# A change to a kernel

A Trainium2 kernel in raw Bass for eight cores. Each change is traced through the code before it is run; then its result is given, and at the end why.

## The inputs

From the reference program:

~~~python
D_MODEL = 1024
BATCH = 4
SEQ = 4096
DEPTH = 1
N_MEM = 256
CONV_WIDTH = D_MODEL
CONV_K = 3
POOL_WINDOWS = (2, 4, 8, 16)
POOL_GROUPS = len(POOL_WINDOWS)
POOL_WIDTH = D_MODEL
POOL_GROUP_DIM = POOL_WIDTH // POOL_GROUPS
X_HEADS = 4
X_HEAD_DIM = D_MODEL // X_HEADS
X_WIDTH = X_HEADS * X_HEAD_DIM
N_BRANCH = 3
D_FF = ((8 * D_MODEL // 3 + 255) // 256) * 256
EPS = 1e-6
IN_SPLITS = (CONV_WIDTH, CONV_WIDTH, CONV_WIDTH, POOL_WIDTH, X_WIDTH, D_MODEL, D_MODEL, D_MODEL)
D_IN = sum(IN_SPLITS)
kernel_name = "hybrid_gated_conv_pool_memxattn_block"
def setup_inputs(seed: int = 0) -> dict:
    key = jax.random.key(seed)
    ks = jax.random.split(key, 20)
    f32 = jnp.float32
    L = DEPTH
    def nrm(k, shape, fan_in):
        return jax.random.normal(k, shape, f32) * (fan_in ** -0.5)
    def gain(k, shape):
        return 1.0 + 0.05 * jax.random.normal(k, shape, f32)
    return {
        "x": jax.random.normal(ks[0], (BATCH, SEQ, D_MODEL), f32),
        "mem": jax.random.normal(ks[1], (BATCH, N_MEM, D_MODEL), f32),
        "norm_mix": gain(ks[2], (L, D_MODEL)),
        "w_in": nrm(ks[3], (L, D_MODEL, D_IN), D_MODEL),
        "conv_w": nrm(ks[4], (L, CONV_K, CONV_WIDTH), CONV_K),
        "w_conv_out": nrm(ks[5], (L, CONV_WIDTH, D_MODEL), CONV_WIDTH),
        "w_pool": nrm(ks[6], (L, POOL_GROUPS, POOL_GROUP_DIM, POOL_GROUP_DIM), POOL_GROUP_DIM),
        "pool_scale": gain(ks[7], (L, POOL_WIDTH)),
        "norm_mem": gain(ks[8], (L, D_MODEL)),
        "w_kv": nrm(ks[9], (L, D_MODEL, 2 * X_WIDTH), D_MODEL),
        "w_xattn_out": nrm(ks[10], (L, X_WIDTH, D_MODEL), X_WIDTH),
        "w_out": nrm(ks[11], (L, D_MODEL, D_MODEL), D_MODEL),
        "norm_ffn": gain(ks[12], (L, D_MODEL)),
        "w_gate": nrm(ks[13], (L, D_MODEL, D_FF), D_MODEL),
        "w_up": nrm(ks[14], (L, D_MODEL, D_FF), D_MODEL),
        "w_down": nrm(ks[15], (L, D_FF, D_MODEL), D_FF),
        "norm_final": gain(ks[16], (D_MODEL,)),
    }
~~~

## The kernel

This version passes the check below. Parts that the changes do not touch are left out, as marked.

~~~python
import numpy as np
import concourse.bass as bass
import concourse.mybir as mybir
from concourse.bass_utils import run_bass_kernel_spmd
F32 = mybir.dt.float32
BF16 = mybir.dt.bfloat16
AF = mybir.ActivationFunctionType
ALU = mybir.AluOpType
AX = mybir.AxisListType
P = 128
D = 1024
KC = 8
# ... lines 13 to 18 left out
NT = TM // P
# ... lines 20 to 32 left out
XS = ("S1", "S2", "S3")
# ... lines 34 to 49 left out
    def at(self, *step):
        sem, value = self.known["over"][step] if self.known else ("counting", 1)
        return self.handle(sem), value
class Engine:
    def __init__(self, engine):
        self.engine, self.passed = engine, {}
    def wait_ge(self, sem, value):
        if self.passed.get(sem.name, 0) < value:
            self.passed[sem.name] = value
            self.engine.wait_ge(sem, value)
# ... lines 60 to 76 left out
    place, before, holder = {}, {}, {}
# ... lines 78 to 141 left out
def emit(nc, known):
    steps = Steps(nc, known)
    done, dma, at = steps.done, steps.dma, steps.at
# ... lines 145 to 169 left out
    ring = sb("ring", (P, RING, SW), BF16)
# ... lines 171 to 208 left out
    def part(product, n):
# ... lines 210 to 226 left out
    def st(norm, which, n=1, rows=P):
# ... lines 228 to 252 left out
    h_sums = {"S1": atoms(40, 2), "S2": atoms(42, 2), "S3": wx[1], "S4": wx[0]}
    pair_sets = {"C": ((1, C_A), (1, U_A)), "X": ((1, G_X), None), "A": ((1, G_A), (1, G_P))}
    def pair_slots(q, g):
        return tuple(("PC", 1, g) if p is None else ("in",) + p + (g,) for p in pair_sets[q])
    def pair_sum(q, j, n):
        k = ("T1", "T2", "T3", "T4").index(n)
        if q == "C":
# ... lines 260 to 263 left out
    def pair_kept(q):
        return T[4][:, 0:TM] if q == "C" else xb(3)
    def pair_odd_tile(q, j):
        if q == "C":
# ... lines 268 to 282 left out
    def tensor(engine):
# ... lines 284 to 309 left out
        def first_c(j, k):
            off, n = FIRST[k]
            o = PS[:, (3 * j + k) * 512:(3 * j + k) * 512 + n]
            room(("C", 0, j, k), 1, 3 * j + k)
            pe.wait_ge(*at("loaded", ("in", 0, C_A, 0)))
            for i in ((0, 1, 2, 3), (4, 5, 6), (7, 8))[k]:
                pe.wait_ge(*at("h", 0, i))
            matmuls([(o, lw(("in", 0, C_A, 0), kc, j * P), h_view(0, kc, off - HALO, n), kc == 0, kc == KC - 1)
                     for kc in range(KC)]).then_inc(
                *done("conv_ps", ("C", 0, j, k), *([("used", ("in", 0, C_A, 0))] if (j, k) == (1, 2) else [])))
# ... lines 320 to 325 left out
        def project(kind, hf, j, slot, sem, history=False):
            pe.wait_ge(*at("loaded", slot))
# ... lines 328 to 334 left out
        def kv(v):
            for hlf in range(2):
# ... lines 337 to 339 left out
                for g in range(2):
                    pe.wait_ge(*at("loaded", ("kv", 4 * v + 2 * hlf + g)))
# ... lines 342 to 345 left out
        def a_fold():
            for n in range(8):
# ... lines 348 to 350 left out
                pe.wait_ge(*at("loaded", ("qT", h)))
# ... lines 352 to 355 left out
        def fold(g, which, hlf):
            slot = ("pT", g) if which == 0 else ("xo", g)
            b = room(("fold", g, which, hlf), 2)
            pe.wait_ge(*at("loaded", slot))
# ... lines 360 to 368 left out
                    if which == 0:
                        l, r = rg(slot, c2 * D + kc * P, c2 * D + (kc + 1) * P), wpool[:, g, c2, :]
                    else:
                        h, mc = kc // 2, kc % 2
                        l = vT[:, 2 * h + c2, mc * P:(mc + 1) * P]
                        r = rg(slot, (2 * h + c2) * 256, (2 * h + c2 + 1) * 256)
                    mms.append((o, l, r, c2 == 0, c2 == 1))
            matmuls(mms).then_inc(*done("fold_ps", ("fold", g, which, hlf), *([("used", slot)] if hlf else [])))
        def score(hf, i):
            b = room(("score", hf, i), 2)
            if hf == 0:
                pe.wait_ge(*at("A", 6))
                pe.wait_ge(*at("A", 7))
            else:
                pe.wait_ge(*at("A back"))
                pe.wait_ge(*at("h", 1, i))
            matmuls([(bank(b + hp), h_view(hf, kc, i * P, P), V_A[hf][:, kc, hp * 512:(hp + 1) * 512],
                      kc == 0, kc == KC - 1) for kc in range(KC) for hp in range(2)]).then_inc(
                *done("score_ps", ("score", hf, i)))
        def merge_chunk(hf, j):
            g = j // 2
            project("Ga", hf, j, ("in", hf, G_A, g), "merge_ps")
            pe.wait_ge(*at("loaded", ("co", hf, g)))
            pe.wait_ge(*at("z", hf, 7))
            over_tokens(("co", hf, j), ("co", hf, g), j % 2, lambda kc, a, n: zT[:, kc, a:a + n], False).then_inc(
                *done("merge_ps", ("co", hf, j), *([("used", ("co", hf, g))] if j % 2 else [])))
            project("PC", hf, j, ("PC", hf, g), "merge_ps", hf == 0)
            project("Gp", hf, j, ("in", hf, G_P, g), "merge_ps")
            project("Gx", hf, j, ("in", hf, G_X, g), "merge_ps")
            pe.wait_ge(*at("loaded", ("VO", hf, g)))
            for i in range(NT):
                pe.wait_ge(*at("pt", hf, i))
            over_tokens(("VO", hf, j), ("VO", hf, g), j % 2, lambda kc, a, n: V_PT[hf][:, kc, a:a + n], False).then_inc(
                *done("merge_ps", ("VO", hf, j), *([("used", ("VO", hf, g))] if j % 2 else [])))
        def pair_product(q, name, j, bk, w, x, first, *used):
            ins = None
            for k in range(4):
                ins = engine.matmul(bank(bk), w(k), x(k), start=first and k == 0, stop=k == 3, skip_group_check=True)
            ins.then_inc(*done("pair_ps", (q + name, j), *used))
        def pair_plain(slot, kh, j):
            return lambda k: lw(slot, kh * 4 + k, j % 2 * P)
        def pair_summed(q, j, n):
            return lambda k: pair_sum(q, j, n)[:, k * P:(k + 1) * P]
        def h_plain(tk, kh):
# ... lines 413 to 439 stand in the diff
            pair_product(q, "P4", j, banks.base[(q + " seeded", j)], pair_summed(q, j, "T4"), h_plain(1, 1), False)
        def merge_pairs(j):
            g = j // 2
            pair_begin("X", j)
            pair_middle("X", j)
            pair_begin("A", j)
            pair_end("X", j)
            pair_middle("A", j)
            pe.wait_ge(*at("loaded", ("co", 1, g)))
            pe.wait_ge(*at("z", 1, 7))
            over_tokens(("co", 1, j), ("co", 1, g), j % 2, lambda kc, a, n: zT[:, kc, a:a + n], False).then_inc(
                *done("merge_ps", ("co", 1, j), *([("used", ("co", 1, g))] if j % 2 else [])))
            pair_end("A", j)
            pe.wait_ge(*at("loaded", ("VO", 1, g)))
            for i in range(NT):
                pe.wait_ge(*at("pt", 1, i))
            over_tokens(("VO", 1, j), ("VO", 1, g), j % 2, lambda kc, a, n: V_PT[1][:, kc, a:a + n], False).then_inc(
                *done("merge_ps", ("VO", 1, j), *([("used", ("VO", 1, g))] if j % 2 else [])))
        def o_tile(hf, i):
            b = room(("o", hf, i), 2, 6 if hf else None)
            for q in range(4):
                pe.wait_ge(*at("loaded", ("wo", hf, q)))
            pe.wait_ge(*at("merged", hf, 7))
            matmuls([(bank(b + nb), V_M[hf][:, kc, i * P:(i + 1) * P],
                      rg(("wo", hf, nb * 2 + kc // 4), (kc % 4) * 512, (kc % 4 + 1) * 512), kc == 0, kc == KC - 1)
                     for nb in range(2) for kc in range(KC)]).then_inc(
                *done("o_ps", ("o", hf, i), *([("used", ("wo", hf, q)) for q in range(4)] if i == NT - 1 else [])))
        def product(name, hf, c, bk, w, x, first, *used):
            ins = None
            for k in range(4):
                ins = engine.matmul(bank(bk), w(k), x(k), start=first and k == 0, stop=k == 3, skip_group_check=True)
            ins.then_inc(*done("gu_ps", (name, hf, c), *used))
        def x_plain(tk, kh):
            return lambda k: HA[:, kh * 4 + k, TOK0 + tk * 512:TOK0 + (tk + 1) * 512]
        def last_product(hf, c):
            pe.wait_ge(*at("up 2", hf, c))
            product("P4", hf, c, banks.base[("guC", hf, c)], lambda k: wx[c % 2][:, 1024 + k * P:1024 + (k + 1) * P],
                    x_plain(1, 1), False)
        def gate_up(hf, c, between):
            s, e_, b = ("gu", hf, c), wx[c % 2], 3 * (c % 2)
            bA, bC, bY = b, b + 1, b + 2
            def ws(o):
                return lambda k: rg(s, o + k * P, o + (k + 1) * P)
            def we(o):
                return lambda k: e_[:, o + k * P:o + (k + 1) * P]
            def sums(n):
                return lambda k: ring[:, PLACE[("xs", n)], k * 512:(k + 1) * 512]
            room(("guA", hf, c), 1, bA)
            pe.wait_ge(*at("w sums", hf, c))
            pe.wait_ge(*at("x sums", hf, 3))
            product("P1", hf, c, bA, ws(0), x_plain(0, 0), True)
            room(("guY", hf, c), 1, bY)
            product("P5", hf, c, bY, we(0), sums("S1"), True)
# ... lines 493 to 497 left out
            product("P6", hf, c, bC, ws(1024), sums("S2"), False)
# ... lines 499 to 502 left out
            product("P7", hf, c, bC, we(512), sums("S3"), False)
# ... lines 504 to 562 left out
        def conv(hf, j, a=None, b=None, c=None):
            g = j // 2
            project("C", hf, j, ("in", hf, C_A, g), "conv_ps", hf == 0)
# ... lines 566 to 592 left out
        for j in range(8):
            pair_begin("C", j)
            pair_middle("C", j)
# ... lines 596 to 599 left out
            if j != 3:
                pair_end("C", j)
# ... lines 602 to 604 left out
            if j == 3:
                pair_end("C", j)
# ... lines 607 to 612 left out
        for hf in range(2):
# ... lines 614 to 620 left out
    def scalar(engine):
# ... lines 622 to 649 left out
        for j in range(2):
            act.wait_ge(*at("gain", 1) if j == 0 else at("a root", 8))
            for k, (off, n) in enumerate(FIRST):
                act.wait_ge(*at("C", 0, j, k))
                fn(ca_of(j)[:, off:off + n], part(("C", 0, j, k), n), AF.Copy).then_inc(
                    *done("conv_act", ("C kept", 0, j) if k == 2 else ("C part", j, k), ("emptied", ("C", 0, j, k))))
# ... lines 656 to 662 left out
        def keep_c(hf, j):
            act.wait_ge(*at("C", hf, j))
# ... lines 665 to 668 left out
            fn(like(ca_of(j)[:, lo_of(hf):TH], hf), projected(("C", hf, j), hf), AF.Copy).then_inc(
                *done("conv_act", ("C kept", hf, j), ("emptied", ("C", hf, j))))
        def tap0(hf, j):
            act.wait_ge(*at("CU", hf, j))
            act.wait_ge(*at("small"))
            if j >= 1:
                act.wait_ge(*at("z", hf, j - 1))
            engine.mul(out=T[2][:, 0:TM], in_=T[1][:, HALO - 2:HALO - 2 + TM], mul=cw(j, 0)).then_inc(
                *done("conv_act", ("tap 0", hf, j)))
# ... lines 678 to 685 left out
        for j in range(2):
            tap0(0, j)
# ... lines 688 to 698 left out
        def softmax(hf, i):
            ex, c = T[5 + i % 2], (i % 4) * 12
            act.wait_ge(*at("maximum", hf, i))
            if i >= 2:
                act.wait_ge(*at("probabilities", hf, i - 2))
            elif hf == 1:
                act.wait_ge(*(at("CU", 1, 3) if i else at("CP4", 3)))
            else:
                act.wait_ge(*at("a normed", 0))
            for h in range(4):
                ins = fn(ex[:, h * 256:(h + 1) * 256], quarter(("score", hf, i), h), AF.Exp, bias=sm[:, c + h:c + h + 1],
                         scale=1.0, accum_out=sm[:, c + 4 + h:c + 5 + h])
            ins.then_inc(*done("exp_act", ("exp", hf, i), ("emptied", ("score", hf, i))))
# ... lines 712 to 721 left out
        for j in range(2, 8):
            keep_c(0, j)
            if j >= 4:
                if j >= 6:
                    fold0(0, j - 6)
                softmax(0, 2 * (j - 4))
            tap0(0, j)
            keep_b(j)
            if j >= 4:
                softmax(0, 2 * (j - 4) + 1)
# ... lines 732 to 770 left out
                *done("gate_act", ("up", hf, j), ("emptied", ("PC", hf, j))))
            if hf == 0:
                act.wait_ge(*at("up", hf, j))
                fn(ust[:, j, :], T[4][:, TH - 16:TH], AF.Copy).then_inc(*done("gate_act", ("up stash", j)))
            if j >= 1:
                act.wait_ge(*at("P gated", hf, j - 1))
            else:
                act.wait_ge(*at("z", hf, 7))
            gate("Gp", hf, j, 1)
            if j >= 1:
                act.wait_ge(*at("merged", hf, j - 1))
            gate("Gx", hf, j, 2)
            if hf == 0 and j in (0, 2, 4):
                fold0(j // 2 + 1, 0)
                fold0(j // 2 + 1, 1)
        for j in range(8):
            merge_chunk(0, j)
        def norm2(user, name, src):
            act.wait_ge(*at(*hb_last(user)))
            fn(hbt(user)[:, :], src, AF.Square, accum_out=st(name, 0)).then_inc(*done("norm_act", ("squared",) + name))
            act.wait_ge(*at("squared", *name))
            root(name).then_inc(*done("norm_act", ("root",) + name))
        def o_norm(i):
            act.wait_ge(*at("x1", 0, i))
            norm2(("c", 0, i), ("o", i), xb(i))
        def pair_keep(q, j):
            b = banks.base[(q + " even", j)]
            act.wait_ge(*at(q + "P1", j))
            for old in sorted(banks.old[(q + " seeded", j)], key=str):
                act.wait_ge(*at("emptied", old))
            fn(bank(b + 1), bank(b), AF.Copy).then_inc(*done("pair_act", (q + "P1 copied", j)))
            act.wait_ge(*at(q + "P5", j))
            if q == "C":
                act.wait_ge(*(at("C odd 2", j - 1) if j else at("pooled", 0, 7)))
            elif q == "A":
                act.wait_ge(*at("X odd 2", j))
            elif j >= 1:
                act.wait_ge(*at("A odd 2", j - 1))
            else:
                act.wait_ge(*at("x1 stored", 0, NT - 1))
                act.wait_ge(*at("normed", "o", NT - 1))
            fn(pair_kept(q)[:, L], bank(b + 2), AF.Copy).then_inc(*done("pair_act", (q + "P5 kept", j)))
        def pair_keep_2(q, j):
            act.wait_ge(*at(q + "P6", j))
# ... lines 815 to 822 stand in the diff
            else:
                act.wait_ge(*at("merged", 0, 7))
# ... lines 825 to 830 stand in the diff
            tap0(1, j)
# ... lines 832 to 841 stand in the diff
                *done("gate_act", ("G" + q.lower() + " gate", 1, j), ("emptied", (q + " even", j)),
                      ("emptied", (q + " seeded", j))))
# ... lines 844 to 849 stand in the diff
                act.wait_ge(*at("merged", 0, 7))
            act.wait_ge(*at("up stash", j))
            fn(T[4][:, HALO - 16:HALO], ust[:, j, :], AF.Copy).then_inc(*done("gate_act", ("history", j)))
            pair_keep("A", j)
            if j >= 1:
                act.wait_ge(*at("merged", 1, j - 1))
            else:
                act.wait_ge(*at("z", 1, 7))
            pair_gate("X", j, 2)
            pair_keep_2("A", j)
            act.wait_ge(*at("A odd 1", j))
            act.wait_ge(*at("A odd 2", j))
            fn(T[1][:, 0:TM], T[1][:, 0:TM], AF.Sigmoid).then_inc(*done("gate_act", ("Gp gate", 1, j)))
            if j >= 1:
                act.wait_ge(*at("A merged", 1, j - 1))
            else:
                act.wait_ge(*at("CU", 1, 6))
            pair_gate("A", j, 0)
        for j in range(8):
            merge_pairs(j)
        def silu(hf, c):
            out = T[roles(hf, c)[2]]
            act.wait_ge(*at("P2", hf, c))
            act.wait_ge(*at("P4", hf, c))
            if c >= 2:
                act.wait_ge(*at("act", hf, c - 2))
            elif hf == 0:
                act.wait_ge(*at("merged", 1, 7))
            else:
                act.wait_ge(*at("y squared", 0, NT - 1) if c == 0 else at("out", 0, 6))
            fn(out[:, 0:TM], of(("guA", hf, c)), AF.Silu).then_inc(
                *done("ffn_act", ("silu", hf, c), ("emptied", ("guA", hf, c)), ("emptied", ("guC", hf, c))))
        def last_norm_squares(hf, i, src):
            act.wait_ge(*at("y", hf, i))
            fn(T[i % 2][:, 0:D], src, AF.Square, accum_out=st(("y", hf, i), 0)).then_inc(
                *done("norm_act", ("y squared", hf, i)))
            act.wait_ge(*at("y squared", hf, i))
            root(("y", hf, i)).then_inc(*done("norm_act", ("y root", hf, i)))
        def y_tile(hf, i):
            return T[TMP_OF[("y", hf, i)]][:, 0:D]
        def gate_up(hf, c):
            kept = T[roles(hf, c)[0]]
            act.wait_ge(*at("P1", hf, c))
            for old in sorted(banks.old[("guC", hf, c)], key=str):
# ... lines 894 to 917 left out
        def last_tile():
            q, i = TMP_OF[("y", 1, NT - 1)], NT - 1
            c = STAT[("y", 1, i)]
            for k, (c0, n) in enumerate(LASTB):
                act.wait_ge(*at("y part", k))
                fn(T[1][:, c0:c0 + n], T[q][:, c0:c0 + n], AF.Square, accum_out=stat[:, c + k:c + k + 1]).then_inc(
                    *done("norm_act", ("y part squared", k)))
            act.wait_ge(*at("y mean 2"))
            act.wait_ge(*at("y part squared", 2))
# ... lines 927 to 947 left out
    def vector(engine):
# ... lines 949 to 973 left out
            engine.tensor_copy(out=gBs[0][:, nb * 512:(nb + 1) * 512], in_=bank(banks.base[("gain", nb)])).then_inc(
                *done("take_dve", ("first gain", nb), ("emptied", ("gain", nb))))
        engine.memset(T[4][:, 0:512], 0.5).then_inc(*done("take_dve", ("warm data",)))
        dve.wait_ge(*at("first gain", 1))
        a_norm(0)
        a_norm(1)
        a_take(0)
        a_norm(2)
        a_take(1)
        a_norm(3)
        a_take(3)
        a_norm(4)
        a_norm(5)
        a_norm(6)
        a_take(4)
        a_take(5)
        a_norm(7)
        a_norm(8)
        for mt in range(2):
            dve.wait_ge(*at("mem root", mt))
            engine.reciprocal(out=st(("mem", mt), 2), in_=st(("mem", mt), 1)).then_inc(*done("norm_dve", ("mem rstd", mt)))
            dve.wait_ge(*at("mem rstd", mt))
            dve.wait_ge(*at("second gain"))
            scaled(hbt(("tpm", mt))[:, :], xb(2 + mt), ("mem", mt), 1).then_inc(*done("norm_dve", ("mem normed", mt)))
        def c_times_u(hf, j):
            lo = lo_of(hf)
            if j >= 1:
                dve.wait_ge(*at("z", hf, j - 1))
            elif hf == 0:
                dve.wait_ge(*at("gain", 1))
            else:
                dve.wait_ge(*at("merged", 0, 7))
            if hf == 1:
                engine.tensor_copy(out=T[1][:, HALO - 2:HALO], in_=pst[:, j, :]).then_inc(*done("conv_dve", ("CU before", j)))
            dve.wait_ge(*at("C kept", hf, j))
            if hf == 0:
                dve.wait_ge(*at("U", 0, j))
                tt(like(T[1][:, lo:TH], 0), thirds(("U", 0, j)), like(ca_of(j)[:, lo:TH], 0), ALU.mult).then_inc(
                    *done("conv_dve", ("CU", 0, j), ("emptied", ("U", 0, j))))
            else:
                dve.wait_ge(*at("C odd 1", j))
                dve.wait_ge(*at("C odd 2", j))
                tt(T[1][:, HALO:TH], pair_odd_tile("C", j), ca_of(j)[:, HALO:TH], ALU.mult).then_inc(
                    *done("conv_dve", ("CU", 1, j)))
# ... lines 1018 to 1023 stand in the diff
                                            in1=T[2][:, 0:TM], op0=ALU.mult, op1=ALU.add).then_inc(
                    *done("conv_dve", ("tap", k, hf, j)))
                dve.wait_ge(*at("tap", k, hf, j))
        def times_b(hf, j):
            if hf == 0:
                dve.wait_ge(*at("B kept", j))
                tt(zT[:, j, :], T[4][:, 0:TM], T[2][:, 0:TM], ALU.mult).then_inc(*done("conv_dve", ("z", 0, j)))
            else:
                dve.wait_ge(*at("B", 1, j))
                if j == 0:
                    dve.wait_ge(*at("co", 0, 7))
                tt(zT[:, j, :], of(("B", 1, j)), T[2][:, 0:TM], ALU.mult).then_inc(
# ... lines 1036 to 1041 stand in the diff
                engine.tensor_copy(out=memT[:, :, P:2 * P],
                                   in_=bank(banks.base[("tpm", 1)]).bitcast(BF16).rearrange("p (k t) -> p k t", k=8)).then_inc(
                    *done("take_dve", ("memT", 1), ("emptied", ("tpm", 1))))
        def maximum(hf, i):
            c = (i % 4) * 12
            dve.wait_ge(*at("score", hf, i))
            if i >= 4:
                dve.wait_ge(*at("exp", hf, i - 4))
            engine.tensor_reduce(out=sm[:, c:c + 4], in_=of(("score", hf, i)).rearrange("p (h m) -> p h m", h=4),
                                 axis=AX.X, op=ALU.max, negate=True).then_inc(*done("soft_dve", ("maximum", hf, i)))
        def probabilities(hf, i):
            c, ex, user = (i % 4) * 12, T[5 + i % 2], ("pt", hf, i)
            dve.wait_ge(*at("exp", hf, i))
            engine.reciprocal(out=sm[:, c + 8:c + 12], in_=sm[:, c + 4:c + 8]).then_inc(*done("soft_dve", ("1/sum", hf, i)))
            dve.wait_ge(*at("1/sum", hf, i))
            dve.wait_ge(*at(*hb_last(user)))
            tt(hbt(user).rearrange("p (h m) -> p h m", h=4), ex[:, 0:D].rearrange("p (h m) -> p h m", h=4),
               sm[:, c + 8:c + 12].unsqueeze(2).broadcast_to((P, 4, 256)), ALU.mult).then_inc(
                *done("soft_dve", ("probabilities", hf, i)))
        def fold1(g, which):
            slot = (("PC", "VO")[which], 0, g)
            dve.wait_ge(*at("fold", g, which, 1))
            if BEFORE[slot]:
                dve.wait_ge(*at("used", BEFORE[slot]))
                if BEFORE[slot][0] in ("PC", "VO"):
                    dve.wait_ge(*at("stored", BEFORE[slot]))
            dve.wait_ge(*at("folded 0", g, which))
            engine.tensor_copy(out=rg(slot, 1024, 2048), in_=of(("fold", g, which, 1))).then_inc(
                *done("take_dve", ("loaded", slot), ("emptied", ("fold", g, which, 1))))
        for j in range(2, 8):
            if j >= 4:
                k = 2 * (j - 4)
                if j >= 6:
                    fold1(0, j - 6)
                if k:
# ... lines 1077 to 1082 stand in the diff
                maximum(0, k + 1)
            if j == 2:
                for n in range(1, 8, 2):
                    dve.wait_ge(*at("afold", n))
                    engine.tensor_scalar(out=mT[:, 4:8, (n // 2) * 256:(n // 2 + 1) * 256],
                                         in0=of(("afold", n)).rearrange("p (k m) -> p k m", k=4),
                                         scalar1=1.0 / 16.0, scalar2=None, op0=ALU.mult).then_inc(
                        *done("take_dve", ("A", n), ("emptied", ("afold", n))))
        def h_sum(part):
            c = slice(part * 256, part * 256 + 256)
            x11, x12, x21, x22 = [h_block(tk, kh)[:, :, c] for tk in range(2) for kh in range(2)]
            out = {m: h_sums[m].rearrange("p (k t) -> p k t", k=4)[:, :, c] for m in h_sums}
            for i in (2 * part, 2 * part + 1, 2 * part + 4, 2 * part + 5):
                dve.wait_ge(*at("h", 1, i))
            for which in range(2):
                dve.wait_ge(*at("fold", 3, which, 1))
            tt(out["S1"], x21, x22, ALU.add).then_inc(*done("sum_dve", ("h S1", part)))
            tt(out["S3"], x11, x21, ALU.subtract).then_inc(*done("sum_dve", ("h S3", part)))
            dve.wait_ge(*at("h S1", part))
            tt(out["S2"], out["S1"], x11, ALU.subtract).then_inc(*done("sum_dve", ("h S2", part)))
            dve.wait_ge(*at("h S2", part))
            tt(out["S4"], x12, out["S2"], ALU.subtract).then_inc(*done("sum_dve", ("h sums", part)))
        def pair_sums(q, j):
            even, odd = pair_slots(q, j // 2)
            b11, b21, b12, b22 = [pair_block(s, kh, j) for s in (even, odd) for kh in range(2)]
            out = {n: pair_sum(q, j, n).rearrange("p (k n) -> p k n", k=4) for n in ("T1", "T2", "T3", "T4")}
            dve.wait_ge(*at("loaded", even))
            dve.wait_ge(*at("loaded", odd))
            if q == "C" and j == 0:
                dve.wait_ge(*at("A+P", 0, 7))
            elif q == "C" and j == 4:
                dve.wait_ge(*at("x1 stored", 0, NT - 1))
                dve.wait_ge(*at("normed", "o", NT - 1))
            elif j >= 1:
                dve.wait_ge(*at(q + "P4", j - 1))
            else:
                i = NT - 4 if q == "X" else NT - 3
                dve.wait_ge(*at("x1 stored", 0, i))
                dve.wait_ge(*at("normed", "o", i))
            tt(out["T1"], b12, b11, ALU.subtract).then_inc(*done("sum_dve", ("T1", q, j)))
            tt(out["T3"], b22, b12, ALU.subtract).then_inc(*done("sum_dve", ("T3", q, j)))
            dve.wait_ge(*at("T1", q, j))
            tt(out["T2"], b22, out["T1"], ALU.subtract).then_inc(*done("sum_dve", ("T2", q, j)))
            dve.wait_ge(*at("T2", q, j))
            tt(out["T4"], b21, out["T2"], ALU.subtract).then_inc(*done("sum_dve", ("pair sums", q, j)))
        def pair_odd(q, j, k):
            out, kept = pair_odd_tile(q, j), pair_kept(q)
            if k == 1:
                dve.wait_ge(*at(q + "P3", j))
                dve.wait_ge(*at(q + "P1+P6 kept", j))
                if q == "C":
# ... lines 1134 to 1141 left out
                tt(out[:, L], bank(banks.base[(q + " odd", j)]), kept[:, R], ALU.add).then_inc(
                    *done("pair_dve", (q + " odd 1", j), ("emptied", (q + " odd", j))))
            else:
                dve.wait_ge(*at(q + "P7", j))
                dve.wait_ge(*at(q + "P5 kept", j))
                tt(out[:, R], bank(banks.base[(q + " seeded", j)]), kept[:, L], ALU.add).then_inc(
                    *done("pair_dve", (q + " odd 2", j)))
# ... lines 1149 to 1153 left out
        def a_merged(hf, j):
# ... lines 1155 to 1158 left out
            else:
                dve.wait_ge(*at("z", hf, 7))
                dve.wait_ge(*at("probabilities", hf, 7))
# ... lines 1162 to 1183 left out
        def merge_chunk(hf, j):
# ... lines 1185 to 1199 left out
            if j == 7:
                pair_sums("C", 0)
# ... lines 1202 to 1206 left out
        def pooled(hf, j):
            grp, w, up = j // 2, 2 << (j // 2), T[4]
            sums, last, free = pool_tiles(w)
            for src, dst, k in sums:
# ... lines 1211 to 1213 left out
                dve.wait_ge(*at("window", hf, j, 2 * k))
            po = T[free]
            ins = engine.scalar_tensor_tensor(out=po[:, 0:TM], in0=T[last][:, HALO:TH], scalar=1.0 / w, in1=up[:, HALO:TH],
                                              op0=ALU.mult, op1=ALU.subtract)
            if hf == 0:
                ins.then_inc(*done("merge_dve", ("pool rest", j)))
                dve.wait_ge(*at("small"))
                tt(tmp16[:, :], T[last][:, HALO:HALO + 16], invc(grp), ALU.mult).then_inc(
                    *done("merge_dve", ("pool start", j)))
                dve.wait_ge(*at("pool start", j))
                ins = tt(po[:, 0:16], tmp16[:, :], up[:, HALO:HALO + 16], ALU.subtract)
            ins.then_inc(*done("merge_dve", ("pooled", hf, j)))
            return po
        def x_sums(hf, p):
            x11, x12, x21, x22 = x_quarter(0, 0, p), x_quarter(0, 1, p), x_quarter(1, 0, p), x_quarter(1, 1, p)
            dve.wait_ge(*at("c", hf, p))
            dve.wait_ge(*at("c", hf, p + 4))
            if hf == 0 and p == 0:
                for n in XS:
                    dve.wait_ge(*at("used", BEFORE[("xs", n)]))
            tt(x_sum("S1", p), x21, x22, ALU.add)
            tt(x_sum("S3", p), x11, x21, ALU.subtract).then_inc(*done("sum_dve", ("x sums taken", hf, p)))
            dve.wait_ge(*at("x sums taken", hf, p))
            tt(x_sum("S2", p), x_sum("S1", p), x11, ALU.subtract).then_inc(*done("sum_dve", ("x S2", hf, p)))
            dve.wait_ge(*at("x S2", hf, p))
            tt(x21, x12, x_sum("S2", p), ALU.subtract).then_inc(*done("sum_dve", ("x sums", hf, p)))
        probabilities(0, 7)
        for j in range(8):
            merge_chunk(0, j)
        def o_add(hf, i):
            dve.wait_ge(*at("o", hf, i))
            dve.wait_ge(*at("o x", hf, i))
            tt(xb(i), of(("o", hf, i)), xb(i), ALU.add).then_inc(*done("res_dve", ("x1", hf, i), ("emptied", ("o", hf, i))))
        def norm2(user, name, src):
            dve.wait_ge(*at("root", *name))
            engine.reciprocal(out=st(name, 2), in_=st(name, 1)).then_inc(*done("norm_dve", ("rstd",) + name))
            dve.wait_ge(*at("rstd", *name))
            dve.wait_ge(*at("third gain"))
            scaled(hbt(user)[:, :], src, name, 0).then_inc(*done("norm_dve", ("normed",) + name))
        def o_step(i):
            if 1 <= i <= NT:
                norm2(("c", 0, i - 1), ("o", i - 1), xb(i - 1))
            if i < NT:
                o_add(0, i)
# ... lines 1258 to 1287 stand in the diff
            dve.wait_ge(*at("loaded", s))
            if c >= 2:
                dve.wait_ge(*at("P7", hf, c - 2))
            tt(wx[c % 2][:, 0:1024].rearrange("p (a b) -> p a b", a=2), quads[:, 2:4, :], quads[:, 0:4:2, :],
               ALU.subtract).then_inc(*done("sum_dve", ("w T1 T3", hf, c)))
            dve.wait_ge(*at("w T1 T3", hf, c))
            tt(rg(s, 1024, 1536), rg(s, 1536, 2048), wx[c % 2][:, 0:512], ALU.subtract).then_inc(
                *done("sum_dve", ("w T2", hf, c)))
        def w_sum_b(hf, c):
            s = ("gu", hf, c)
            dve.wait_ge(*at("w T2", hf, c))
            if c >= 2:
                dve.wait_ge(*at("P4", hf, c - 2))
            tt(wx[c % 2][:, 1024:1536], rg(s, 512, 1024), rg(s, 1024, 1536), ALU.subtract).then_inc(
                *done("sum_dve", ("w sums", hf, c)))
        def merge_pairs(j):
            if j >= 1:
# ... lines 1305 to 1310 stand in the diff
            po = pooled(1, j)
            if 2 <= j <= 5:
                x_sums(0, j - 2)
            pair_odd("A", j, 1)
            pair_odd("A", j, 2)
            if j < 7:
                pair_sums("X", j + 1)
            p_gated(1, j, po)
            if j < 7:
                pair_sums("A", j + 1)
            else:
                dve.wait_ge(*at("AP3", 7))
                w_sum_a(0, 0)
# ... lines 1324 to 1330 stand in the diff
        def y_tile(hf, i):
            return T[TMP_OF[("y", hf, i)]][:, 0:D]
        def last_norm(hf, i):
            dve.wait_ge(*at("y root", hf, i))
            engine.reciprocal(out=st(("y", hf, i), 2), in_=st(("y", hf, i), 1)).then_inc(*done("norm_dve", ("y rstd", hf, i)))
            dve.wait_ge(*at("y rstd", hf, i))
            dve.wait_ge(*at("fourth gain"))
            scaled(y_tile(hf, i), y_tile(hf, i), ("y", hf, i), 1).then_inc(*done("norm_dve", ("y normed", hf, i)))
        def activated(hf, c):
            up, si = roles(hf, c)[1:]
            dve.wait_ge(*at("silu", hf, c))
            dve.wait_ge(*at("up 1", hf, c))
            dve.wait_ge(*at("up 2", hf, c))
            if hf == 1 and c == 0:
                dve.wait_ge(*at("down", 0, NT - 1))
            tt(actT[:, c, :], T[si][:, 0:TM], T[up][:, 0:TM], ALU.mult).then_inc(*done("ffn_dve", ("act", hf, c)))
        def up_1(hf, c):
            kept, up = roles(hf, c)[:2]
            dve.wait_ge(*at("P3", hf, c))
            dve.wait_ge(*at("P1+P6 kept", hf, c))
            if hf == 1 and c < 2:
                dve.wait_ge(*at("out", 0, (5, 4)[c]))
            tt(T[up][:, L], bank(banks.base[("guY", hf, c)]), T[kept][:, R], ALU.add).then_inc(
                *done("ffn_dve", ("up 1", hf, c), ("emptied", ("guY", hf, c))))
        def up_2(hf, c):
            kept, up = roles(hf, c)[:2]
            dve.wait_ge(*at("P7", hf, c))
            dve.wait_ge(*at("P5 kept", hf, c))
            tt(T[up][:, R], bank(banks.base[("guC", hf, c)]), T[kept][:, L], ALU.add).then_inc(
                *done("ffn_dve", ("up 2", hf, c)))
        def gate_up(hf, c):
            if c >= 1:
                up_2(hf, c - 1)
            if c + 1 < NF:
                w_sum_a(hf, c + 1)
            if hf == 0 and 3 <= c <= 6:
                o_add(1, 2 * c - 6)
            if c + 1 < NF:
                w_sum_b(hf, c + 1)
            if c >= 1:
                activated(hf, c - 1)
            elif hf == 1:
                last_norm(0, NT - 1)
            if hf == 0 and 3 <= c <= 6:
                o_add(1, 2 * c - 5)
# ... lines 1376 to 1394 left out
        def last_tile():
# ... lines 1396 to 1398 left out
            for k, (c0, n) in enumerate(LASTB):
                y = T[q][:, c0:c0 + n]
                dve.wait_ge(*at("down", 1, i, k))
                tt(y, part(("down", 1, i, k), n), y, ALU.add).then_inc(*done("res_dve", ("y part", k)))
                dve.wait_ge(*at("y part", k))
                tt(T[0][:, c0:c0 + n], y, gBs[1][:, c0:c0 + n], ALU.mult).then_inc(*done("norm_dve", ("y gained", k)))
                if k == 1:
                    dve.wait_ge(*at("y part squared", 1))
# ... lines 1407 to 1417 left out
        for hf in range(2):
# ... lines 1419 to 1424 left out
    def gpsimd(engine):
        pool = Engine(engine)
        def load(slot, src):
# ... lines 1428 to 1432 left out
            engine.dma_start(out=rg(slot, 0, SW), in_=src).then_inc(*dma("slot%d" % PLACE[slot], ("loaded", slot)))
# ... lines 1434 to 1438 left out
        engine.dma_start(out=ident[:, :], in_=ident_d.ap()).then_inc(*dma("ident_loaded", ("ident",)))
# ... lines 1440 to 1452 left out
        engine.dma_start(out=atoms(42, 2), in_=w_pool_d.ap()).then_inc(*dma("wpool_loaded", ("wpool",)))
# ... lines 1454 to 1493 left out
    def sync(engine):
# ... lines 1495 to 1499 left out
        engine.dma_start(out=grow, in_=gains_d[0, 0:1, :]).then_inc(*dma("grow_loaded", ("grow",)))
        engine.dma_start(out=T[6][0:HALO, 0:D], in_=x_d[0:HALO, :]).then_inc(*dma("x0_loaded", ("x", 0)))
        for i in range(NT):
            engine.dma_start(out=xs(i), in_=x_rows(i)).then_inc(*dma("x%d_loaded" % (i + 1), ("x", i + 1)))
        engine.dma_start(out=small[:, :], in_=small_d.ap()).then_inc(*dma("small_loaded", ("small",)))
        engine.dma_start(out=gBs[1][:, :], in_=gains_d[1]).then_inc(*dma("gain1_loaded", ("second gain",)))
# ... lines 1506 to 1510 left out
        engine.dma_start(out=a_scr.ap(), in_=atoms(16, 8)).then_inc(*dma("a_stored", ("A stored",)))
        def turn_probabilities(hf, i):
            sp.wait_ge(*at("probabilities", hf, i))
# ... lines 1514 to 1518 left out
        def store_fold(g, which):
            slot, scr = (("PC", "VO")[which], 0, g), (pc_scr, vo_scr)[which]
            sp.wait_ge(*at("loaded", slot))
# ... lines 1522 to 1529 left out
        def load_o(hf, i):
            if hf == 0 and i < 4:
                sp.wait_ge(*at("b normed", i + 4))
            elif hf == 0 or i < 4:
                sp.wait_ge(*at("x1 stored", 0, i - 4 if hf == 0 else i + 4))
                sp.wait_ge(*at("normed", "o", i - 4 if hf == 0 else i + 4))
                if hf == 1 and i != 2:
                    sp.wait_ge(*{0: at("XP4", 7), 1: at("AP4", 7), 3: at("A odd 2", 7)}[i])
# ... lines 1538 to 1576 left out
        engine.dma_start(out=atoms(8, 8), in_=a_scr.ap()).then_inc(*dma("a_loaded", ("A back",)))
# ... lines 1578 to 1644 left out
        for hf in range(2):
# ... lines 1646 to 1666 left out
    B, S, _ = x.shape
# ... lines 1668 to 1716 left out
    in_maps, (B, S) = _host_inputs(inputs)
# ... lines 1718 to 1726 left out
~~~

## The check

Each version is built for the chip and then run in the instruction-level simulator with its race detector on. The run must end, and the outputs must be finite and agree with the reference within bounds. A version can fail by a data race, a semaphore race, a deadlock, NaN or inf, wrong values, a read of memory that it has not written, or a refusal by the build. The simulator fills memory that was never written with NaN and refuses most reads of bytes that still belong to an earlier tile.

## Change 1, to the kernel above

~~~diff
--- before.py
+++ after.py
@@ -413,27 +413,38 @@
             return lambda k: HB[:, kh * 4 + k, tk * 512:(tk + 1) * 512]
         def h_summed(n):
             return lambda k: h_sums[n][:, k * 512:(k + 1) * 512]
+        def h_ready(name):
+            for part in range(2):
+                pe.wait_ge(*at(name, part))
         def pair_begin(q, j):
             even = pair_slots(q, j // 2)[0]
             b = banks.turn(3)
             room((q + " even", j), 1, b)
             pe.wait_ge(*at("loaded", even))
-            pe.wait_ge(*at("pair sums", q, j))
-            for p in range(2):
-                pe.wait_ge(*at("h sums", p))
+            for i in range(NT):
+                pe.wait_ge(*at("h", 1, i))
             pair_product(q, "P1", j, b, pair_plain(even, 0, j), h_plain(0, 0), True)
             room((q + " odd", j), 1, b + 2)
+            pe.wait_ge(*at("T1", q, j))
+            h_ready("h S1")
             pair_product(q, "P5", j, b + 2, pair_summed(q, j, "T1"), h_summed("S1"), True)
         def pair_middle(q, j):
             even, odd = pair_slots(q, j // 2)
             b = banks.base[(q + " even", j)]
             banks.put((q + " seeded", j), b + 1, 1)
             pe.wait_ge(*at(q + "P1 copied", j))
+            pe.wait_ge(*at("T2", q, j))
+            h_ready("h S2")
             pair_product(q, "P6", j, b + 1, pair_summed(q, j, "T2"), h_summed("S2"), False)
+            pe.wait_ge(*at("pair sums", q, j))
             pair_product(q, "P2", j, b, pair_plain(even, 1, j), h_plain(0, 1), False, *([("used", even)] if j % 2 else []))
             pe.wait_ge(*at(q + "P5 kept", j))
+            pe.wait_ge(*at("loaded", odd))
+            h_ready("h sums")
             pair_product(q, "P3", j, b + 2, pair_plain(odd, 1, j), h_summed("S4"), False, *([("used", odd)] if j % 2 else []))
             pe.wait_ge(*at(q + "P1+P6 kept", j))
+            pe.wait_ge(*at("T3", q, j))
+            h_ready("h S3")
             pair_product(q, "P7", j, b + 1, pair_summed(q, j, "T3"), h_summed("S3"), False)
         def pair_end(q, j):
             pe.wait_ge(*at(q + " odd 2", j))
@@ -815,8 +826,6 @@
             fn(pair_kept(q)[:, R], bank(banks.base[(q + " seeded", j)]), AF.Copy).then_inc(
                 *done("pair_act", (q + "P1+P6 kept", j)))
         def keep_pair_c(j):
-            pair_keep("C", j)
-            pair_keep_2("C", j)
             act.wait_ge(*at("CP4", j))
             if j >= 2:
                 act.wait_ge(*at("CU", 1, j - 2))
@@ -825,6 +834,8 @@
             fn(ca_of(j)[:, HALO:TH], of(("C even", j)), AF.Copy).then_inc(
                 *done("conv_act", ("C kept", 1, j), ("emptied", ("C even", j)), ("emptied", ("C seeded", j))))
         for j in range(4):
+            pair_keep("C", j)
+            pair_keep_2("C", j)
             keep_pair_c(j)
             if 3 * j < NT:
                 o_norm(3 * j)
@@ -832,10 +843,13 @@
             for i in range(3 * j + 1, min(3 * j + 3, NT)):
                 o_norm(i)
         for j in range(4, 8):
+            pair_keep("C", j)
+            pair_keep_2("C", j)
+            if j > 4:
+                softmax(1, 2 * (j - 4) - 1)
             keep_pair_c(j)
+            tap0(1, j)
             softmax(1, 2 * (j - 4))
-            tap0(1, j)
-            softmax(1, 2 * (j - 4) + 1)
         def pair_gate(q, j, tile):
             act.wait_ge(*at(q + "P4", j))
             fn(T[tile][:, 0:TM], of((q + " even", j)), AF.Sigmoid).then_inc(
@@ -844,6 +858,8 @@
         def merge_pairs(j):
             pair_keep("X", j)
             pair_keep_2("X", j)
+            if j == 0:
+                softmax(1, NT - 1)
             if j >= 1:
                 act.wait_ge(*at("pooled", 1, j - 1))
             else:
@@ -1018,6 +1034,7 @@
             dve.wait_ge(*at("CU", hf, j))
             if hf == 0:
                 engine.tensor_copy(out=pst[:, j, :], in_=T[1][:, TH - 2:TH]).then_inc(*done("conv_dve", ("CU stash", j)))
+        def taps(hf, j):
             dve.wait_ge(*at("tap 0", hf, j))
             for k in (1, 2):
                 engine.scalar_tensor_tensor(out=T[2][:, 0:TM], in0=T[1][:, HALO - 2 + k:HALO - 2 + k + TM], scalar=cw(j, k),
@@ -1036,6 +1053,7 @@
                     *done("conv_dve", ("z", 1, j), ("emptied", ("B", 1, j))))
         for j in range(2):
             c_times_u(0, j)
+            taps(0, j)
             times_b(0, j)
             if j == 0:
                 dve.wait_ge(*at("tpm", 1))
@@ -1077,6 +1095,7 @@
                     probabilities(0, k - 1)
                 maximum(0, k)
             c_times_u(0, j)
+            taps(0, j)
             times_b(0, j)
             if j >= 4:
                 probabilities(0, k)
@@ -1258,30 +1277,34 @@
         for j in range(4):
             pair_odd("C", j, 1)
             pair_odd("C", j, 2)
-            if 3 * j <= NT + 1:
-                o_step(3 * j)
+            o_step(3 * j)
+            pair_sums("C", j + 1)
             c_times_u(1, j)
-            pair_sums("C", j + 1)
             if j < 3:
                 o_step(3 * j + 1)
+            taps(1, j)
             times_b(1, j)
             if j < 3:
                 o_step(3 * j + 2)
         for j in range(4, 8):
             k = 2 * (j - 4)
             if k:
-                probabilities(1, k - 1)
+                probabilities(1, k - 2)
+                maximum(1, k - 1)
             pair_odd("C", j, 1)
             pair_odd("C", j, 2)
+            if k:
+                probabilities(1, k - 1)
             maximum(1, k)
-            c_times_u(1, j)
             if j < 7:
                 pair_sums("C", j + 1)
+            c_times_u(1, j)
+            taps(1, j)
             times_b(1, j)
-            probabilities(1, k)
-            maximum(1, k + 1)
             if j >= 6:
                 pair_sums(("X", "A")[j - 6], 0)
+        probabilities(1, NT - 2)
+        maximum(1, NT - 1)
         def w_sum_a(hf, c):
             s = ("gu", hf, c)
             quads = rg(s, 0, SW).rearrange("p (a b) -> p a b", a=4)
@@ -1305,6 +1328,8 @@
                 x_merged(1, j - 1)
             pair_odd("X", j, 1)
             pair_odd("X", j, 2)
+            if j == 0:
+                probabilities(1, NT - 1)
             dve.wait_ge(*at("X odd 1", j))
             dve.wait_ge(*at("X odd 2", j))
             dve.wait_ge(*at("history", j))
@@ -1324,7 +1349,6 @@
                 w_sum_b(0, 0)
             a_merged(1, j)
             p_added(1, j, po)
-        probabilities(1, 7)
         for j in range(8):
             merge_pairs(j)
         x_merged(1, 7)
~~~

### Trace

**Step 1. The hunks in order.**
- `pair_begin`/`pair_middle`: the single wait on "pair sums" and "h sums" is split into waits per product, on "T1", "T2", "T3", "pair sums", "h S1", "h S2", "h S3" and "h sums". P1 gains waits on "h".
- `keep_pair_c`: its `pair_keep` and `pair_keep_2` calls move to the two callers.
- Scalar j=4..7: the odd softmax of trip j moves into trip j+1, after `pair_keep_2`. The even softmax moves after `tap0`. `softmax(1, 7)` moves into `merge_pairs(0)`.
- `c_times_u` is cut in two, the second part named `taps`. Both hf=0 callers call both parts.
- Vector, hf=1: `pair_sums("C", j+1)` goes before `c_times_u`, `taps` goes later, and the maxima and probabilities are shifted.
- `probabilities(1, 7)` moves into `merge_pairs(0)`, after both `pair_odd("X", 0, ...)` calls.

**Step 2. Do the product operands have writers under the awaited names?** P1 reads the raw even block and HB: "loaded" of `even` and "h" 1, 0..7 are awaited.
- P5 reads T1 and S1: `("T1", q, j)` and `("h S1", part)` for both parts.
- P6 reads T2 and S2: "T2" and "h S2".
- P3 reads raw `odd` and S4: "loaded" odd and "h sums", the increment on S4.
- P7 reads T3 and S3: "T3" and "h S3", both existing increments.
- P4 reads T4, whose increment is "pair sums", awaited before P2 on the same queue.

All of these names appear in printed `done(...)` calls, so every operand has its wait.

**Step 3. Can a ring slot be freed while vector still reads it?** P2 signals `("used", even)` on odd j, and vector reads b11 and b21 of that slot in `pair_sums`. The new `pe.wait_ge(*at("pair sums", q, j))` stands right before P2. The last read of the even slot is b21 in the T4 subtraction, which carries that very increment. P3 signals odd's use later still. The slots stay held until vector has finished.

**Step 4. Are the sums overwritten too early?** `pair_sums("C", j+1)` waits `at(q + "P4", j - 1)`, which is P4 of the current j. P4 is the last product of the pair, and the Trainium skill's TensorE page says matmuls start and complete in program order, so P5 to P7 have finished reading too.

For j+1=4 the waits are "x1 stored" 7 and "normed" o 7. Vector issues `norm2` for tile 7 in `o_step(8)` at j=2, and scalar's `o_norm(7)` is also at j=2. Those waits are met. At j=3 `o_step(9)` does nothing, as NT is 8, so the lost condition changes nothing.

**Step 5. Does the earlier `pair_sums` make a cycle in j=0..3?** It waits CP4 of j, and `pair_end` needs "C odd 2" of j, issued earlier on vector. The moved `c_times_u(1, j)` needs "C kept", which itself needs CP4, so this adds no PE dependency. For "loaded" of a new group the ring's prior users matter. `c_times_u` empties no slot and no PSUM for hf=1.

Scalar runs `keep_pair_c`, `o_norm(3j)`, then `tap0`. Vector's `o_step(3j+1)` before `taps` needs only the root of tile 3j, which precedes `tap0`. Order is consistent.

**Step 6. Softmax trips by hand.**
- Trip 4. Scalar: keep, keep 2, C kept, tap0, softmax 0. Vector: pair_odd, maximum 0, pair_sums 5, CU, taps, z.
- Trip 5. Vector: probabilities 0, maximum 1, pair_odd, probabilities 1, maximum 2. Scalar: keep, keep 2, softmax 1, C kept, tap0, softmax 2.
  - probabilities 0 needs exp 0, from the end of trip 4.
  - softmax 1 needs maximum 1 and CU 1,3.
  - pair_odd needs keep 2, ahead of softmax 1.
  - probabilities 1 needs exp 1, which does not need anything behind it on vector.
- Trip 7, k=6: probabilities 4, maximum 5, pair_odd, probabilities 5, maximum 6; softmax 5 and then 6.
- After the loop: probabilities 6, maximum 7. In `merge_pairs(0)`, scalar runs keep X, keep 2 X, softmax 7; vector runs pair_odd X, then probabilities 7.

Each of 0..7 occurs once in each role and in order. softmax 7 needs probabilities 5, done. No cycle between these two engines.

**Step 7. Shared small buffers.** `sm` columns are `(i % 4) * 12`; maximum i waits exp i-4. ex is T[5 + i%2], and softmax i waits probabilities i-2. Tile 7 uses T[6], and its probabilities read precedes `pooled(1, 0)` on vector, which waits on "window" before it writes `po`. X's kept half is `xb(3)`, the X gate is T[2], history is T[4]. The lines of `pair_odd_tile` for X and of `pool_tiles` are left out; the printed accesses show no clash.

**Step 8. PSUM: does the later softmax hold a bank that the next pair needs?** softmax 1 now follows `pair_keep("C", 5)`, which needs CP1 of 5. If the banks of pair 5 covered those of score 1, PE's `room` would wait on `emptied` of score 1 and nothing could move. The same holds for the `banks.old` wait on the seeded bank. The score calls and the body of `banks.turn` are left out. If one cursor rotates over eight banks and score 1 comes right before pair 5, the three new banks miss the two just taken; with another order this is not shown. The risk remains open.

**Step 9. Score 0, emptied later.** softmax 0 follows `tap0(1, 4)`, which needs CU 1,4 and thus CP4 of 4. A PE instruction before that P4 would have to want score 0's banks for a cycle. Unseen lines decide this as well.

**Step 10. The VO product and sync.** PE awaits "pt" 1,7 only after `pair_end("A", 0)` in `merge_pairs`, and begin A and middle X come earlier. probabilities 7 needs pair_odd X of 0, which needs only P3, P7 and the keeps of X. The printed `load_o(1, ...)` waits are on XP4 7 and later, so they feed nothing that X of 0 needs.

**Step 11. T[1] and T[2] after the split.** `tap0` waits CU and z of j-1 and writes T[2]. `taps` begins with `dve.wait_ge(*at("tap 0", hf, j))`, and `times_b` follows. For hf=0 the two parts run back to back, as before. No read moves ahead of its writer.

**Step 12. Weighing.** No data race, wrong operand or missing name turned up. The riskiest new access is P1 and P2 reading raw slots ahead of the sums, closed by "loaded", "h" and the "pair sums" wait before P2. The remaining danger is a deadlock over PSUM banks from the delayed softmax, in unseen allocation lines. The forecast is a pass, with that deadlock as the main alternative.

Verdict before the run: it passes the check (chance of passing: 75 in 100).

### Result

The version passed the check. It also gave the right result on a Trainium2 chip.

## Why change 1 passed

A near version failed with a data race:

~~~text
RaceCondition: Single-core race (core 0)
WRITE(ring) without proper synchronization with prior op READ(ring) which is DVE instruction #365, but this WRITE is only synchronized with DVE instructions through #364. The current op is SDMA packets on SWDGE queue 0 (qPoolDynamic) engines 0,1,2,3,4,5,6,7,8,9,10,11,12,13,14,15 (#75 on engine 0).
Prior Instruction I-8192 : DVE TensorTensor out=[dt.bfloat16@arena_set+34304:[[45056, 128], [1, 512]]] in=[dt.bfloat16@ring_set+1152:[[24576, 128], [256, 4], [1, 128]], dt.bfloat16@arena_set+33280:[[45056, 128], [1, 512]]] op=AluOpType.subtract  update:S[sum_dve]++1
[cut]
~~~

From that version to this one:

~~~diff
--- before.py
+++ after.py
@@ -437,4 +437,5 @@
             h_ready("h S2")
             pair_product(q, "P6", j, b + 1, pair_summed(q, j, "T2"), h_summed("S2"), False)
+            pe.wait_ge(*at("pair sums", q, j))
             pair_product(q, "P2", j, b, pair_plain(even, 1, j), h_plain(0, 1), False, *([("used", even)] if j % 2 else []))
             pe.wait_ge(*at(q + "P5 kept", j))
@@ -448,5 +449,4 @@
         def pair_end(q, j):
             pe.wait_ge(*at(q + " odd 2", j))
-            pe.wait_ge(*at("pair sums", q, j))
             pair_product(q, "P4", j, banks.base[(q + " seeded", j)], pair_summed(q, j, "T4"), h_plain(1, 1), False)
         def merge_pairs(j):
~~~

The place that could most easily break is the even ring slot. In the old kernel `pe.wait_ge(*at("pair sums", q, j))` stood ahead of P1, so every vector read of the pair's raw blocks was done before any product. The change starts P1, P5 and P6 sooner. On odd j, P2 signals `("used", even)`, which lets the slot be reloaded. Vector's last read of that slot is b21 in `tt(out["T4"], b21, out["T2"], ALU.subtract)`, and this carries the "pair sums" increment.

The new `pe.wait_ge(*at("pair sums", q, j))` just before P2 keeps the release behind that read.

The near version waited for "pair sums" only in `pair_end`, after P2. Its PE had waited for "T2" before P6, so the release covered vector only up to that subtraction. The message says so: the SDMA write to `ring` is ordered through #364, while DVE #365 is a `subtract` reading `ring_set+1152` with a second operand in the arena, updating `sum_dve`. That is T4, a ring block minus T2: of the four sums only T2 and T4 take one raw block and one earlier sum, and T2 was already covered by PE's wait. The two runs differ only in where this wait stands.

The rule comes from the code and the message: a use signal must follow every reader of the slot, on vector as well as PE, unless the reload itself waits for that read, as with "stored".

The trace in hindsight. The forecast was right, and step 3 decided it: it names b21 as the last read of the even slot and the wait before P2 as the guard, a wait that the near version had only after P2.

Step 2 is false in "All of these names appear in printed `done(...)` calls": "h" appears in no printed one, and the printed `load` announces "loaded" through `dma(...)`. Step 5 is false in "needs only the root of tile 3j": `o_step(3j+1)` also runs `o_add(0, 3j+1)`, which waits on "o" and "o x" of that tile, and `norm2` waits on "third gain".

Step 10 is false in "The printed `load_o(1, ...)` waits are on XP4 7 and later": tiles 0 to 3 also wait on "x1 stored" and "normed" of `i + 4`, and tile 2 has none of the three waits in the table. Its conclusion stands, though its "needs only P3, P7 and the keeps of X" passes over lines 1134 to 1141 of `pair_odd`, which are left out.

Step 12 is false in "P1 and P2 reading raw slots ahead of the sums": P2 follows "pair sums"; only P1 is ahead.

Steps 8 and 9 rested on left-out bank lines. The pass settles their deadlock doubt for the simulator, and the chip run for that run.

To carry over. When one wait ahead of a group of products is split per product, check that the product that signals a slot's "used" still waits for the last read of that slot by any other engine, not just for its own operands, unless the reload itself waits for that read.
